# A change to a kernel

A Trainium2 kernel in Tile. Each change is traced through the code before it is run; then its result is given, and at the end why.

## The inputs

From the reference program:

~~~python
D_MODEL = 1024
BATCH = 1
SEQ = 1024
DEPTH = 2
CHUNK = 64
Q_BLOCK = 128
FOX_HEADS = 8
FOX_HEAD_DIM = 64
FOX_WIDTH = FOX_HEADS * FOX_HEAD_DIM
POOL_WINDOWS = (2, 4, 8, 16)
POOL_GROUPS = len(POOL_WINDOWS)
POOL_WIDTH = D_MODEL - FOX_WIDTH
POOL_GROUP_DIM = POOL_WIDTH // POOL_GROUPS
EVEN_IN_WIDTH = 3 * FOX_WIDTH + FOX_HEADS + POOL_WIDTH
LRU_WIDTH = D_MODEL
LRU_HEADS = 4
LRU_HEAD_DIM = LRU_WIDTH // LRU_HEADS
CONV_WIDTH = 4
LRU_C = 8.0
D_FF = -(-8 * D_MODEL // (3 * 256)) * 256
RMS_EPS = 1e-6
DEPTH_2 = 1
MLSTM_HEADS = 4
MLSTM_WIDTH = D_MODEL
MLSTM_HEAD_DIM = MLSTM_WIDTH // MLSTM_HEADS
MLSTM_CHUNK = 128
S5_WIDTH = D_MODEL // 2
S5_GROUP = 16
S5_GROUPS = S5_WIDTH // S5_GROUP
S5_STATE = 64
DT_MIN = 0.001
DT_MAX = 0.1
N_BRANCHES = 2
NORM_EPS = 1e-6
IN_TOTAL = 3 * MLSTM_WIDTH + 2 * MLSTM_HEADS + 2 * S5_WIDTH + N_BRANCHES * D_MODEL
_first_inputs = second_inputs
_narrow_inputs = second_inputs
_drawn_inputs = setup_inputs
def setup_inputs(seed=0):
    out = dict(first_inputs(seed))
    for name, value in second_inputs(seed + 1).items():
        if name != "x":
            out[name + "_2"] = value
    return out
def setup_inputs(seed=0):
    import zlib
    import numpy as np
    out = dict(_drawn_inputs(seed))
    spreads = {}
    factors = {'od_b_a': 22.238, 'od_b_x': 8.0, 'b_i_2': 3.681, 'b_glu_2': 2.885}
    for name, (base, spread) in spreads.items():
        noise = np.random.default_rng([zlib.crc32(name.encode()), seed]).standard_normal(out[name].shape)
        drawn = base * np.exp(spread * noise) if base else spread * noise
        out[name] = __import__('jax').numpy.asarray(drawn.astype(out[name].dtype))
    for name, factor in factors.items():
        out[name] = (out[name] * factor).astype(out[name].dtype)
    return out
~~~

## The kernel

This version passes the check below. Parts that the changes do not touch are left out, as marked.

~~~python
from contextlib import ExitStack
import numpy as np
import concourse.bass as bass
import concourse.tile as tile
from concourse import mybir
from concourse._compat import with_exitstack
from concourse.masks import make_identity
F32 = mybir.dt.float32
F32R = mybir.dt.float32r
BF16 = mybir.dt.bfloat16
AF = mybir.ActivationFunctionType
ALU = mybir.AluOpType
AX = mybir.AxisListType
PSUM = bass.MemoryType.PSUM
D = 1024
NT = 8
T = 512
NH = 2
FFT = 22
EPS = 1e-6
NEG = -1e30
GATE, UP, DOWN = 0, 22, 0
I32 = mybir.dt.int32
PI = 3.141592653589793
MAGIC = 12582912.0
def f(ap):
    return ap.bitcast(F32)
class Model:
    def __init__(self, ctx, tc, io, slots=29, nraw=3, nwsp=4, nt2=14):
        self.tc, self.nc, self.io = tc, tc.nc, io
        nc = self.nc
        P = lambda name, bufs=1, **k: ctx.enter_context(tc.tile_pool(name=name, bufs=bufs, **k))
# ... lines 33 to 36 left out
        self.dp = P("dram", space=bass.MemoryType.DRAM)
        c = self.cp
        self.ident = c.tile([128, 128], F32, name="ident")
        make_identity(nc, self.ident)
        self.ones2 = c.tile([128, 2], F32, name="ones2")
        nc.vector.memset(self.ones2, 1.0)
        self.pv = c.tile([128, io["pv"].shape[1]], F32, name="pvt")
        nc.sync.dma_start(self.pv, io["pv"])
        self.setup()
    bg = None
    def tick(self, n=1):
        for _ in range(n):
            if self.bg is not None and next(self.bg, StopIteration) is StopIteration:
                self.bg = None
    def drain(self):
        while self.bg is not None:
            self.tick()
    def setup(self):
        pass
    def col(self, name, k, n=1):
        o = self.io["pvmap"][name] + k
        return self.pv[:, o:o + n]
    def _t(self, shape, dt, tag, bufs, name):
        return self.p.tile(list(shape), dt, tag=tag, bufs=bufs, name=name)
    def t4(self, name, shape=(128, 2, T), dt=F32R):
        return self._t(shape, dt, "t4", self.nslots, name)
    def t2(self, name, shape=(128, T), dt=F32, tag="t2", bufs=None):
        return self._t(shape, dt, tag, bufs or self.nt2, name)
    def small(self, name, shape, dt=F32, bufs=2):
        return self._t(shape, dt, name, bufs, name)
    def ps(self, name, shape=(128, T), dt=F32):
        return self.pp.tile(list(shape), dt, tag="ps", bufs=6, name=name)
    def pn(self, name, shape=(128, T), dt=F32):
        return self.pp.tile(list(shape), dt, tag="pn", bufs=2, name=name)
    def wtile(self, src):
        nc = self.nc
        nk = src.shape[1]
        raw = self.p.tile([128, 8, 128], F32, tag="raw", bufs=self.nraw, name="raw")
        nc.sync.dma_start(raw[:, :nk], src)
        sp = self.p.tile([128, 2, 8, 128], F32R, tag="wsp", bufs=self.nwsp, name="wsp")
        s = raw[:, :nk]
        nc.gpsimd.tensor_scalar(sp[:, 0, :nk], s, 1.0, 0.0, ALU.mult, ALU.add)
        nc.vector.tensor_tensor(sp[:, 1, :nk], s, f(sp[:, 0, :nk]), ALU.subtract)
        return sp
    def wpair(self, arr, c, ks=slice(None)):
        return [self.wtile(arr[2 * c + i][:, ks]) for i in range(2)]
    def mm3(self, ps, sp, xs, ks=None, wk0=0):
        nc = self.nc
        n = len(xs)
        for k in range(n):
            h, l = sp[:, 0, wk0 + k], sp[:, 1, wk0 + k]
            nc.tensor.matmul(ps, h, xs[k][:, 0], start=k == 0, stop=False)
            nc.tensor.matmul(ps, h, xs[k][:, 1], start=False, stop=False)
            nc.tensor.matmul(ps, l, xs[k][:, 0], start=False, stop=k == n - 1)
    def split(self, src, name, scale=1.0, dst=None):
        nc = self.nc
        t = dst if dst is not None else self.t4(name)
        nc.scalar.activation(t[:, 0], src, AF.Copy, scale=scale)
        if scale == 1.0:
            nc.vector.tensor_tensor(t[:, 1], src, f(t[:, 0]), ALU.subtract)
        else:
            nc.vector.scalar_tensor_tensor(t[:, 1], src, scale, f(t[:, 0]), ALU.mult, ALU.subtract)
        return t
    def sumsq(self, xs):
        acc = None
        for x in xs:
            for i in range(2):
                acc = self.sumsq_step(acc, x[:, i])
        return acc
    def sumsq_step(self, acc, src):
        nc = self.nc
        q = self.t2("sq", tag="sq", bufs=2)
        nc.scalar.activation(q, src, AF.Square)
        if acc is not None:
            nc.vector.tensor_tensor(q, q, acc, ALU.add)
        return q
    def colsum(self, ss):
        pst = self.pn("sst")
        for b in range(4):
            self.nc.tensor.matmul(pst[:, 2 * b:2 * b + 2], ss[:, 128 * b:128 * b + 128], self.ones2, start=True, stop=True)
        return pst
    def rstd(self, ss, inv_n, eps=EPS):
        nc = self.nc
        pst = self.colsum(ss)
        v = self.small("nv", [128, 4])
        nc.vector.tensor_scalar(v, pst[:, 0:8:2], inv_n, eps, ALU.mult, ALU.add)
        s = self.small("nsq", [128, 4])
        nc.scalar.activation(s, v, AF.Sqrt)
        r = self.small("nr", [128, 4], bufs=4)
        nc.vector.reciprocal(r, s)
        t = self.small("nt", [128, 4])
        nc.vector.tensor_tensor(t, v, r, ALU.mult)
        nc.vector.tensor_tensor(t, t, r, ALU.mult)
        nc.vector.tensor_scalar(t, t, -0.5, 1.5, ALU.mult, ALU.add)
        nc.vector.tensor_tensor(r, r, t, ALU.mult)
        return r
    def bcast(self, r):
        pb = self.pn("rb")
        for b in range(4):
            self.nc.tensor.transpose(pb[:, 128 * b:128 * b + 128], r[:, b:b + 1].to_broadcast([128, 128]), self.ident)
        return pb
    def norm_apply(self, x, r, gname, gi):
        nc = self.nc
        pb = self.bcast(r)
        out = []
        for k in range(NT):
            hf = self.t2("hf", tag="hf", bufs=2)
            nc.vector.scalar_tensor_tensor(hf, x[k // 2][:, k % 2], self.col(gname, gi * NT + k), pb, ALU.mult, ALU.mult)
            out.append(self.split(hf, "xs"))
        return out
    def residual(self, x, m, ss, gname, gi):
        nc = self.nc
        pb = self.bcast(self.rstd(ss, 1.0 / D))
        s2 = None
        for k in range(NT):
            mf = self.t2("mf", tag="hf", bufs=2)
            nc.vector.scalar_tensor_tensor(mf, m[k // 2][:, k % 2], self.col(gname, gi * NT + k), pb, ALU.mult, ALU.mult)
            xa = x[k // 2][:, k % 2]
            nc.vector.tensor_tensor(xa, xa, mf, ALU.add)
            s2 = self.sumsq_step(s2, xa)
        return s2
    def proj_out(self, w, xs):
        nc = self.nc
        m, ss = [], None
        for c in range(4):
            mt = self.t4("m", dt=F32)
            for i, sp in enumerate(self.wpair(w, c)):
                ps = self.ps("po")
                self.mm3(ps, sp, xs)
                nc.scalar.activation(mt[:, i], ps, AF.Copy)
                ss = self.sumsq_step(ss, mt[:, i])
            m.append(mt)
        return m, ss
    def ffn(self, xs, l, hook=None, groups=(6, 6, 4, 6)):
        nc, io = self.nc, self.io
        m = [self.t4("macc", dt=F32) for _ in range(4)]
        ss = None
# ... lines 174 to 192 left out
                    pd = self.ps("pd")
# ... lines 194 to 203 left out
        return m, ss
    def load_x(self, src):
        x = []
        for k in range(4):
            t = self.t4("x", dt=F32)
            self.nc.sync.dma_start(t, src[256 * k:256 * k + 256].rearrange("(i p) t -> p i t", p=128))
            x.append(t)
        return x
    def store_x(self, dst, x):
        for k in range(4):
            self.nc.sync.dma_start(dst[256 * k:256 * k + 256].rearrange("(i p) t -> p i t", p=128), x[k])
# ... lines 215 to 218 left out
        nc.scalar.activation(e, e, AF.Exp, scale=-1.0)
# ... lines 220 to 232 left out
    def setup_l1(self):
# ... lines 234 to 238 left out
        self.sp4 = c.tile([128, NT], F32, name="sp4")
        self.nsp4 = c.tile([128, NT], F32, name="nsp4")
        self.hba = c.tile([128, NT], F32, name="hba")
        self.hbx = c.tile([128, NT], F32, name="hbx")
# ... lines 243 to 247 left out
        self.l1_halo = c.tile([128, NT, 3], F32, name="l1h")
        self.l1_carry = c.tile([128, NT], F32, name="l1c")
    def conv4(self, ps, wname, bname, k, halo, first, last, name):
        nc = self.nc
        w = lambda i: self.col(wname, i * NT + k)
        y = self.t2(name)
        nc.scalar.activation(y, ps, AF.Identity, scale=w(3), bias=self.col(bname, k))
# ... lines 255 to 262 left out
    def gelu2(self, ps, name, shape=(128, T)):
        nc = self.nc
        t = self.t2(name, shape)
        nc.scalar.activation(t, ps, AF.Square)
        nc.gpsimd.tensor_scalar(t, t, 0.044715, 1.0, ALU.mult, ALU.add)
        nc.vector.tensor_tensor(t, t, ps, ALU.mult)
        nc.scalar.activation(t, t, AF.Tanh, scale=0.7978845608028654)
        nc.vector.scalar_tensor_tensor(t, t, 1.0, ps, ALU.add, ALU.mult)
        return t
    def odd(self, xs, h):
        nc, io = self.nc, self.io
        out = []
        for hd in range(4):
            xc, xcs = [], []
            for i, sp in enumerate(self.wpair(io["od_in"], 4 + hd)):
# ... lines 278 to 282 left out
                xcs.append(self.split(y, "xcs"))
            wax = self.wpair(io["od_ax"], hd)
            gate = self.wpair(io["od_in"], hd)
            for i in range(2):
                k = 2 * hd + i
                pr = self.ps("pr")
                self.mm3(pr, wax[i], xcs, wk0=0)
                a = self.t2("ra")
                nc.scalar.activation(a, pr, AF.Tanh, scale=0.5, bias=self.hba[:, k:k + 1])
                s4, n4 = self.sp4[:, k:k + 1], self.nsp4[:, k:k + 1]
                ty = self.t2("rt")
                nc.scalar.activation(ty, a, AF.Tanh, scale=s4, bias=s4)
                nc.scalar.activation(a, a, AF.Exp, scale=n4, bias=n4)
                e = self.t2("re")
                nc.scalar.activation(e, a, AF.Square)
                nc.vector.scalar_tensor_tensor(e, e, 1.0, ty, ALU.add, ALU.mult)
                nc.scalar.activation(e, e, AF.Sqrt, scale=0.25)
                pi = self.ps("pi")
                self.mm3(pi, wax[i], xcs, wk0=2)
                nc.scalar.activation(ty, pi, AF.Tanh, scale=0.5, bias=self.hbx[:, k:k + 1])
                nc.vector.scalar_tensor_tensor(ty, ty, 1.0, xc[i], ALU.add, ALU.mult)
                nc.vector.tensor_tensor(ty, ty, e, ALU.mult)
                hs = self.t2("rh")
                nc.vector.tensor_tensor_scan(hs, a, ty, 0.0 if h == 0 else self.l1_carry[:, k:k + 1], ALU.mult, ALU.add)
                if h < NH - 1:
                    nc.vector.tensor_copy(self.l1_carry[:, k:k + 1], hs[:, T - 1:])
                pg = self.ps("pg")
                self.mm3(pg, gate[i], xs)
                t = self.gelu2(pg, "gl")
                nc.vector.tensor_tensor(t, t, hs, ALU.mult)
                out.append(self.split(t, "yo", 0.5))
        return out
    def setup_l0(self):
        nc, c = self.nc, self.cp
        self.ident_bf = c.tile([128, 128], BF16, name="ident_bf")
        nc.vector.tensor_copy(self.ident_bf, self.ident)
        self.mt = c.tile([128, 512], BF16, name="mask_t")
        nc.vector.memset(self.mt, 0.0)
        ms = self.t2("mask_f", [128, 128])
        nc.vector.memset(ms, 0.0)
        nc.gpsimd.affine_select(ms, ms, pattern=[[-1, 128]], compare_op=ALU.is_ge, fill=NEG, base=0, channel_multiplier=1)
        nc.vector.tensor_copy(self.mt[:, 384:], ms)
        ms = self.t2("mask_f", [128, 128])
        nc.vector.memset(ms, 0.0)
        nc.gpsimd.affine_select(ms, ms, pattern=[[1, 128]], compare_op=ALU.is_ge, fill=NEG, base=0, channel_multiplier=-1)
        self.ms = c.tile([128, 128], BF16, name="mask_s")
        nc.vector.tensor_copy(self.ms, ms)
        self.sel = c.tile([128, 192], F32R, name="sel")
        nc.vector.memset(f(self.sel), 0.0)
        nc.vector.memset(f(self.sel[:, 64:128]), 1.0)
        self.pcnt = c.tile([128, 4, 16], F32, name="pcnt")
        for g in range(4):
            w = 2 << g
            for t in range(w):
                nc.gpsimd.memset(self.pcnt[:, g, t:t + 1], 1.0 / (t + 1))
        self.phalo = c.tile([128, 4, 16], F32, name="phalo")
        self.f_carry = c.tile([8, 1], F32, name="f_carry")
        self.xsd = [self.dp.tile([128, NT, 2, T], F32, name=f"xsd{h}") for h in range(NH)]
        self.cd = self.dp.tile([8, 2, NH * T], F32, name="cd")
    def xs_store(self, xs, h):
        for k in range(NT):
            self.nc.sync.dma_start(self.xsd[h][:, k], f(xs[k]))
    def xs_load(self, h):
        out = []
        for k in range(NT):
            t = self.t4("xs")
            self.nc.sync.dma_start(f(t), self.xsd[h][:, k])
            out.append(t)
        return out
    def wcols(self, src, name, nk=8, n=8):
        nc = self.nc
        raw = self.small(name + "r", [128, nk, n])
        nc.sync.dma_start(raw, src)
        sp = self.small(name, [128, 2, nk, n], F32R)
        nc.scalar.activation(sp[:, 0], raw, AF.Copy)
        nc.vector.tensor_tensor(sp[:, 1], raw, f(sp[:, 0]), ALU.subtract)
        return sp
    def log_sigmoid(self, x, shape):
        nc = self.nc
        l = self.log1p_exp(x, shape)
        nc.vector.scalar_tensor_tensor(l, x, 0.0, l, ALU.min, ALU.subtract)
        return l
    def rows8(self, xs, w, bias):
        nc = self.nc
        sp = self.wcols(w, "w8")
        pf = self.pn("pf")
        self.mm3(pf[:8], sp, xs)
        fs = self.t2("fs")
        nc.scalar.activation(fs[:8], pf[:8], AF.Identity, bias=bias)
        pt = self.pn("pft")
        for b in range(4):
            nc.tensor.transpose(pt[:, 8 * b:8 * b + 8], fs[:8, 128 * b:128 * b + 128], self.ident[:8, :8])
        x = self.small("fx", [128, 32])
        nc.vector.tensor_copy(x, pt[:, :32])
        return x
    def forget(self, xs, h):
        nc = self.nc
        x = self.rows8(xs, self.io["ev_f"], self.col("ev_b_f", 0)[:8])
        lf = self.log_sigmoid(x, [128, 32])
        pc = self.pn("pc")
        for b in range(4):
            nc.tensor.transpose(pc[:8, 128 * b:128 * b + 128], lf[:, 8 * b:8 * b + 8], self.ident)
        cs = self.t2("cs")
        nc.vector.tensor_tensor_scan(cs[:8], self.ones2[:8, :1].to_broadcast([8, T]), pc[:8], 0.0 if h == 0 else self.f_carry, ALU.mult, ALU.add)
        if h < NH - 1:
            nc.vector.tensor_copy(self.f_carry, cs[:8, T - 1:])
        cc = self.t4("cc")
        nc.scalar.activation(cc[:8, 0], cs[:8], AF.Copy, scale=-1.0)
        nc.vector.scalar_tensor_tensor(cc[:8, 1], cs[:8], -1.0, f(cc[:8, 0]), ALU.mult, ALU.subtract)
        nc.sync.dma_start(self.cd[:, :, h * T:h * T + T], f(cc[:8]))
    def alloc_k(self):
        nc = self.nc
        ka = [self.t4("ka", [128, NH * T]) for _ in range(4)]
        kl = [self.t4("kl", [128, NH * T]) for _ in range(4)]
        for t in ka:
            nc.vector.memset(f(t[64:96]), 1.0)
            nc.vector.memset(f(t[96:128]), 0.0)
        return ka, kl
    def attn_proj(self, xs, g, h, K, V):
        nc, io = self.nc, self.io
        ka, kl = K
        c0 = h * T
        wq = self.wpair(io["ev_in"], g)
        Q = []
        for i in range(2):
            ps = self.ps("pq")
            self.mm3(ps, wq[i], xs)
            for e in range(2):
                src = ps[64 * e:64 * e + 64]
                q = self.t4("q")
                nc.vector.memset(f(q[64:96, 0]), 0.0)
                nc.vector.memset(f(q[96:128, 0]), 1.0)
                nc.scalar.activation(q[:64, 0], src, AF.Copy, scale=0.125)
                nc.scalar.activation(q[:64, 1], src, AF.Copy, scale=0.125)
                nc.vector.scalar_tensor_tensor(q[64:128, 1], src, 0.125, f(q[:64, 0]), ALU.mult, ALU.subtract)
                Q.append(q)
        wk = self.wpair(io["ev_in"], 2 + g)
        for i in range(2):
            ps = self.ps("pk")
            self.mm3(ps, wk[i], xs)
            for e in range(2):
                src = ps[64 * e:64 * e + 64]
                a, l = ka[2 * i + e][:, c0:c0 + T], kl[2 * i + e][:, c0:c0 + T]
                nc.scalar.activation(a[:64], src, AF.Copy)
                nc.scalar.activation(l[64:128], src, AF.Copy)
                nc.vector.tensor_tensor(l[:64], src, f(a[:64]), ALU.subtract)
        for e in range(4):
            nc.sync.dma_start(f(ka[e][96:98, c0:c0 + T]), self.cd[4 * g + e, :, c0:c0 + T])
        wv = self.wpair(io["ev_in"], 4 + g)
        vt = []
        for i in range(2):
            ps = self.ps("pv")
            self.mm3(ps, wv[i], xs)
            vf = self.t2("vf")
            nc.scalar.activation(vf, ps, AF.Copy)
            vt.append(vf)
        for b in range(4):
            v = self.t2("v", [128, 4, 2, 64], F32R)
            pt = self.ps("pvt", [128, 256])
            for i in range(2):
                nc.tensor.transpose(pt[:, 128 * i:128 * i + 128], vt[i][:, 128 * b:128 * b + 128], self.ident)
            pt = pt.rearrange("p (e d) -> p e d", d=64)
            nc.scalar.activation(v[:, :, 0], pt, AF.Copy)
            nc.vector.tensor_tensor(v[:, :, 1], pt, f(v[:, :, 0]), ALU.subtract)
            V.append(v)
        return Q
    def attn_max(self, Q, K, h):
        nc = self.nc
        ka = K[0]
        for e in range(4):
            mx = self.small("mx", [128, 2, 4])
            for b in range(4):
                for ch in range(h + 1):
                    w = T if ch < h else 128 * b + 128
                    pm = self.ps("pm")
                    nc.tensor.matmul(pm[:, :w], Q[e][:, 0, 128 * b:128 * b + 128], ka[e][:, ch * T:ch * T + w], start=True, stop=True)
                    if ch < h:
                        nc.vector.tensor_reduce(mx[:, ch, b:b + 1], pm[:, :w], AX.X, ALU.max)
                    else:
                        junk = self.small("junk", [128, T], BF16, bufs=1)
                        nc.vector.tensor_tensor_reduce(out=junk[:, :w], in0=pm[:, :w], in1=self.mt[:, T - w:], op0=ALU.add, op1=ALU.max,
                                                       scale=1.0, scalar=NEG, accum_out=mx[:, ch, b:b + 1])
            if h:
                nc.vector.tensor_tensor(mx[:, 0], mx[:, 0], mx[:, 1], ALU.max)
            pt = self.pn("pmt")
            nc.tensor.transpose(pt[:4, :128], mx[:, 0], self.ident)
            nm = self.small("nm", [4, 128], F32R)
            nc.scalar.activation(nm, pt[:4, :128], AF.Copy, scale=-1.0)
            nc.sync.dma_start(f(Q[e][64:65, 0, :]).rearrange("p (b t) -> p b t", b=4), f(nm))
    def attn(self, Q, K, V, h, out):
        nc = self.nc
        ka, kl = K
        n = 4 * h + 4
        for e in range(4):
            po = self.pn("pout")
            acc = None
            for j in range(n):
                t0 = max(0, j - 4 * h) * 128
                w = T - t0
                px = self.ps("px")[:, :w]
                sb = slice(128 * j, 128 * j + 128)
                nc.tensor.matmul(px, ka[e][:, sb], Q[e][:, 0, t0:], start=True, stop=False)
                nc.tensor.matmul(px, kl[e][:, sb], Q[e][:, 1, t0:], start=False, stop=j < 4 * h)
                if j >= 4 * h:
                    nc.tensor.matmul(px[:, :128], self.ident_bf, self.ms, start=False, stop=True)
                p = self.t2("p")[:, :w]
                nc.scalar.activation(p, px, AF.Exp)
                P = self.t4("P")[:, :, :w]
                nc.scalar.activation(P[:, 0], p, AF.Copy)
                nc.vector.tensor_tensor(P[:, 1], p, f(P[:, 0]), ALU.subtract)
                hi = lambda **k: nc.tensor.matmul(po[:, t0:], V[j][:, e].rearrange("p a d -> p (a d)"), P[:, 0], **k)
                lo = lambda **k: nc.tensor.matmul(po[:64, t0:], V[j][:, e, 0], P[:, 1], **k)
                if j == 0:
                    hi(start=True, stop=False)
                    lo(start=False, stop=False)
                else:
                    lo(start=False, stop=False)
                    hi(start=False, stop=j == n - 1)
                if acc is None:
                    acc = p
                else:
                    nc.gpsimd.tensor_tensor(acc[:, t0:], acc[:, t0:], p, ALU.add)
            if e % 2 == 0:
                of = self.t2("of")
                pd = self.pn("pden")
            ac = self.split(acc, "acc")
            r0 = 64 * (e % 2)
            sel = self.sel[:, 64 - r0:192 - r0]
            nc.tensor.matmul(pd, sel, ac[:, 0], start=e % 2 == 0, stop=False)
            nc.tensor.matmul(pd, sel, ac[:, 1], start=False, stop=e % 2 == 1)
            tl = self.t2("tl")
            nc.scalar.activation(tl[:64], po[64:128], AF.Copy)
            nc.vector.tensor_tensor(of[r0:r0 + 64], po[:64], tl[:64], ALU.add)
            if e % 2:
                rec = self.t2("rec")
                nc.vector.reciprocal(rec, pd)
                nc.vector.tensor_tensor(of, of, rec, ALU.mult)
                out.append(self.split(of, "ao"))
    def pool(self, xs, h, out):
        nc, io = self.nc, self.io
        pw = self.wtile(io["ev_pw"])
        for c in range(2):
            for i, sp in enumerate(self.wpair(io["ev_in"], 6 + c)):
                g = 2 * c + i
                w = 2 << g
                ps = self.ps("pu")
                self.mm3(ps, sp, xs)
                u = self.t4("u", [128, T + 16], F32)
                if h == 0:
                    nc.gpsimd.memset(u[:, :16], 0.0)
                else:
                    nc.vector.tensor_copy(u[:, :16], self.phalo[:, g])
                nc.scalar.activation(u[:, 16:], ps, AF.Copy)
                if h < NH - 1:
                    nc.vector.tensor_copy(self.phalo[:, g], u[:, T:])
                s, lo = u, 0
                k = 1
                while k < w:
                    s2 = self.t4("us", [128, T + 16], F32)
                    lo += k
                    nc.vector.tensor_tensor(s2[:, lo:], s[:, lo:], s[:, lo - k:T + 16 - k], ALU.add)
                    s = s2
                    k *= 2
                if h == 0:
                    nc.vector.tensor_tensor(s[:, 16:16 + w], s[:, 16:16 + w], self.pcnt[:, g, :w], ALU.mult)
                    nc.vector.tensor_scalar(s[:, 16 + w:], s[:, 16 + w:], 1.0 / w, None, ALU.mult)
                    nc.vector.tensor_tensor(s[:, 16:], s[:, 16:], u[:, 16:], ALU.subtract)
                else:
                    nc.vector.scalar_tensor_tensor(s[:, 16:], s[:, 16:], 1.0 / w, u[:, 16:], ALU.mult, ALU.subtract)
                pl = self.split(s[:, 16:], "pl")
                pp = self.ps("pp")
                self.mm3(pp, pw, [pl], wk0=g)
                pf = self.t2("pf")
                nc.scalar.activation(pf, pp, AF.Copy, scale=self.col("ev_pool_scale", g))
                out.append(self.split(pf, "pout"))
    def even(self, xs_fn):
        out = [[], []]
        for g in range(2):
            K, V = self.alloc_k(), []
            Q = [None, None]
            for h in range(NH):
                if g == 0:
                    xs = xs_fn(h)
                    self.xs_store(xs, h)
                    self.forget(xs, h)
                else:
                    xs = self.xs_load(h)
                Q[h] = self.attn_proj(xs, g, h, K, V)
                self.attn_max(Q[h], K, h)
            for h in range(NH):
                self.attn(Q[h], K, V, h, out[h])
        for h in range(NH):
            self.pool(self.xs_load(h), h, out[h])
        return out
    def setup_b2(self):
        nc, c = self.nc, self.cp
        self.hskip = c.tile([128, NT], F32, name="hskip")
        self.hhg = c.tile([128, NT], F32, name="hhg")
        self.hbglu = c.tile([128, 4], F32, name="hbglu")
        for t, n, w in ((self.hskip, "skip_a_2", 8), (self.hhg, "head_g_2", 8), (self.hbglu, "b_glu_2", 4)):
            nc.vector.tensor_scalar(t, self.col(n, 0, w), 0.5, None, ALU.mult)
        self.c_halo = c.tile([128, NT, 3], F32, name="c_halo")
        self.m_carry = c.tile([4, 1], F32, name="m_carry")
        self.ncol = c.tile([128, 4, 2, 2], F32R, name="ncol")
        self.ones_r = c.tile([128, 128], F32R, name="ones_r")
        nc.vector.memset(f(self.ones_r), 1.0)
        self.halfpi = c.tile([128, 1], F32, name="halfpi")
        nc.vector.memset(self.halfpi, PI / 2)
        d = self.dp.tile
        self.mrow = [d([4, 3, T], F32, name=f"mrow{h}") for h in range(NH)]
        self.cst = [d([128, 2, 2, 256], F32, name=f"cst{i}") for i in range(4)]
        self.s5w = [d([128, 2, 2, 128], F32, name=f"s5w{g}") for g in range(16)]
        self.s5o = [d([128, 2, 2, 128], F32, name=f"s5o{g}") for g in range(16)]
        self.s5k = [d([128, 2, 128], F32, name=f"s5k{g}") for g in range(16)]
        self.s5r = [d([128, 2, 256], F32, name=f"s5r{g}") for g in range(16)]
        self.ubd = [d([128, 2, 4, 256], F32, name=f"ubd{k}") for k in range(4)]
        self.yd = [d([128, 4, 256], F32, name=f"yd{k}") for k in range(4)]
        self.oad = [d([128, NT, 2, T], F32, name=f"oad{h}") for h in range(NH)]
        self.xres = [d([D, T], F32, name=f"xres{h}") for h in range(NH)]
        self.rho4 = c.tile([128, 16], F32, name="rho4")
    def exp_acc(self, x):
        nc = self.nc
        S = [128, 16]
        k, r, p = (self.small("sx" + s, S) for s in "krp")
        nc.vector.tensor_scalar(k, x, 1.4426950408889634, -150.0, ALU.mult, ALU.max)
        nc.vector.tensor_scalar(k, k, 130.0, MAGIC, ALU.min, ALU.add)
        nc.vector.tensor_scalar(k, k, MAGIC, None, ALU.subtract)
        nc.vector.scalar_tensor_tensor(r, k, -0.693359375, x, ALU.mult, ALU.add)
        nc.vector.scalar_tensor_tensor(r, k, 2.12194440e-4, r, ALU.mult, ALU.add)
# ... lines 612 to 621 left out
    def cmul(self, o, a, b, tmp, eng=None):
        e = eng or self.nc.vector
        e.tensor_tensor(tmp[0], a[0], b[0], ALU.mult)
        e.tensor_tensor(tmp[1], a[1], b[1], ALU.mult)
        e.tensor_tensor(tmp[0], tmp[0], tmp[1], ALU.subtract)
        e.tensor_tensor(tmp[1], a[0], b[1], ALU.mult)
        e.tensor_tensor(o[1], a[1], b[0], ALU.mult)
        e.tensor_tensor(o[1], o[1], tmp[1], ALU.add)
        e.tensor_copy(o[0], tmp[0])
    def s5_tables(self):
        nc, io = self.nc, self.io
        S = [128, 16]
        V, G = nc.vector, nc.gpsimd
        big = self.t4("s5c", [128, 64, 16], F32)
        used = [0]
        def sm(n):
            used[0] += 1
            return big[:, used[0] - 1]
# ... lines 640 to 652 left out
        t0, t1 = sm("t0"), sm("t1")
# ... lines 654 to 666 left out
        nc.scalar.activation(cs, t1, AF.Sin, scale=-1.0, bias=self.halfpi)
# ... lines 668 to 677 left out
        E = [(sm(f"er{k}"), sm(f"ei{k}")) for k in range(8)]
# ... lines 679 to 709 left out
        GT = 4
        for g0 in range(0, 16, GT):
            B = self.t4("s5B", [128, 4, GT, 16], F32)
            nc.sync.dma_start(B, io["s5_bc"][:, :, g0:g0 + GT])
            W = self.t2("s5W", [128, 2, GT, 4, 16])
            X = self.t4("s5E", [128, 2, GT, 5, 16], F32)
# ... lines 716 to 761 left out
        for g0 in range(0, 16, 2):
            R = self.t4("s5R", [128, 2, 2, 256], F32)
# ... lines 764 to 782 left out
    def s5_in(self, xs, h):
        nc, io = self.nc, self.io
        for c in range(2):
            for i, sp in enumerate(self.wpair(io["w2_in"], 12 + c)):
                ps = self.ps("pub")
                self.mm3(ps, sp, xs)
                v = ps.rearrange("p (b j) -> p j b", j=4)
                u = self.t4("ub", [128, 2, 4, 128])
                nc.scalar.activation(u[:, 0], v, AF.Copy)
                nc.vector.tensor_tensor(u[:, 1], v, f(u[:, 0]), ALU.subtract)
                nc.sync.dma_start(self.ubd[2 * c + i][:, :, :, 128 * h:128 * h + 128], f(u))
    def s5_main(self):
        nc = self.nc
        V, G = nc.vector, nc.gpsimd
        for gt in range(16):
            k, q = gt // 4, 32 * (gt % 4)
            UW = self.t4("s5UW", [128, 2, 512])
            U = UW[:, 0].rearrange("p (l b) -> p l b", l=2)
            W = UW[:, 1].rearrange("p (c l m) -> p c l m", c=2, l=2)
# ... lines 802 to 804 left out
            RM = self.t4("s5RM", [128, 2, 2, 256], F32)
# ... lines 806 to 833 left out
            OK = self.t4("s5OK", [128, 2, 512])
            O = OK[:, 0].rearrange("p (c l m) -> p c l m", c=2, l=2)
            K = OK[:, 1, :256].rearrange("p (l m) -> p l m", l=2)
# ... lines 837 to 852 left out
    def mgates(self, xs, h):
        nc = self.nc
        V = nc.vector
# ... lines 856 to 867 left out
        A = self.t2("mA")
# ... lines 869 to 872 left out
        ac = self.small("macol", [128, 4, 4])
        V.tensor_copy(ac, pa[:, :16].rearrange("p (b e) -> p b e", e=4))
        M = self.t2("mM")
# ... lines 876 to 886 left out
    def mhead(self, xs, ac, hd, h):
        nc, io = self.nc, self.io
        V, G = nc.vector, nc.gpsimd
        rb = self.t4("mrb", [128, 2, T], F32)
        nc.sync.dma_start(rb, self.mrow[h][hd:hd + 1, 0:2].to_broadcast([128, 2, T]))
        if h:
# ... lines 893 to 895 left out
            C = self.t4("mC", [128, 2, 2, 256])
# ... lines 897 to 912 left out
        kf, vf = [], []
# ... lines 914 to 948 left out
        pd = self.pn("mpd")
# ... lines 950 to 964 left out
        for j in range(4):
# ... lines 966 to 977 left out
            S = self.t4("mS")[:, :, :w]
# ... lines 979 to 1004 left out
        ss = None
# ... lines 1006 to 1028 left out
    def mkeys(self, hd, kf, ac, rb):
        nc = self.nc
        G = nc.gpsimd
# ... lines 1032 to 1046 left out
    def mstate(self, hd, kw, acc, vs):
        nc = self.nc
        V = nc.vector
        C = self.t4("mCw", [128, 2, 2, 256])
# ... lines 1051 to 1063 left out
    def merge(self, xs, oa, h):
        nc, io = self.nc, self.io
        V, G = nc.vector, nc.gpsimd
        yn, ys = [], []
        for k in range(4):
            t = self.t2("y5", [128, 4, 128])
            nc.sync.dma_start(t, self.yd[k][:, :, 128 * h:128 * h + 128])
            y = self.t2("y5n")
            G.tensor_scalar(y.rearrange("p (b i) -> p i b", i=4), t, 1.0, 0.0, ALU.mult, ALU.add)
            yn.append(y)
            ys.append(self.split(y, "y5s", 0.5))
        yb = []
        for c in range(2):
            wz = self.wpair(io["w2_in"], 14 + c)
            wg = self.wpair(io["w2_glu"], c)
            for i in range(2):
                k = 2 * c + i
                ps = self.ps("pzb")
                self.mm3(ps, wz[i], xs)
                z = self.t2("zb")
                nc.scalar.activation(z, ps, AF.Tanh, scale=0.5)
                V.scalar_tensor_tensor(z, z, 1.0, ps, ALU.add, ALU.mult)
                pg = self.ps("pgl")
                self.mm3(pg, wg[i], ys)
                t = self.t2("glu")
                nc.scalar.activation(t, pg, AF.Tanh, scale=0.5, bias=self.hbglu[:, k:k + 1])
                V.scalar_tensor_tensor(t, t, 1.0, yn[k], ALU.add, ALU.mult)
                V.tensor_tensor(t, t, z, ALU.mult)
                yb.append(self.split(t, "yb", 0.125))
        out = []
        for c in range(4):
            w1, wa = self.wpair(io["w2_in"], 16 + c), self.wpair(io["w2_ao"], c)
            pr = []
            for i in range(2):
                ps = self.ps("pg1")
                self.mm3(ps, w1[i], xs)
                t = self.t2("g1")
                nc.scalar.activation(t, ps, AF.Tanh, scale=0.5)
                pa = self.ps("pya")
                self.mm3(pa, wa[i], oa)
                V.scalar_tensor_tensor(t, t, 1.0, pa, ALU.add, ALU.mult)
                pr.append(t)
            w2, wb = self.wpair(io["w2_in"], 20 + c), self.wpair(io["w2_bo"], c)
            for i in range(2):
                ps = self.ps("pg2")
                self.mm3(ps, w2[i], xs)
                t = self.t2("g2")
                nc.scalar.activation(t, ps, AF.Tanh, scale=0.5)
                pb = self.ps("pyb")
                self.mm3(pb, wb[i], yb)
                V.scalar_tensor_tensor(t, t, 1.0, pb, ALU.add, ALU.mult)
                V.tensor_tensor(t, t, pr[i], ALU.add)
                out.append(self.split(t, "mrg", 0.5))
        return out
    def block2(self, xs_fn, x_fn, out_fn):
        io = self.io
        xs = [None, None]
        for h in range(NH):
            xs[h] = xs_fn(h)
            self.s5_in(xs[h], h)
            if h:
                self.xs_store(xs[h], h)
        self.bg = self.s5_main()
        for h in range(NH):
            if h:
                xs[h] = self.xs_load(h)
            ac = self.mgates(xs[h], h)
            for hd in range(4):
                for i, t in enumerate(self.mhead(xs[h], ac, hd, h)):
                    self.nc.sync.dma_start(self.oad[h][:, 2 * hd + i], f(t))
            self.drain()
            oa = []
            for k in range(NT):
                oa.append(self.t4("oa"))
                self.nc.sync.dma_start(f(oa[k]), self.oad[h][:, k])
            mg = self.merge(xs[h], oa, h)
            m, ss = self.proj_out(io["w2_o"], mg)
            x = x_fn(h)
            self.residual(x, m, ss, "norm_post_g_2", 0)
            out_fn(h, x)
    def run(self, out):
        io = self.io
        x, r, xs = [None, None], [None, None], [None, None]
        def load(h):
            return self.load_x(io["x"][:, h * T:h * T + T])
        def first(h):
            t = load(h)
            return self.norm_apply(t, self.rstd(self.sumsq(t), 1.0 / D), "mix_pre_g", 0)
        def finish(h, m, ss, g, l):
            r[h] = self.rstd(self.residual(x[h], m, ss, g, l), 1.0 / D)
        y = self.even(first)
        for h in range(NH):
            m, ss = self.proj_out(io["ev_out"], y[h])
            x[h] = load(h)
            finish(h, m, ss, "mix_post_g", 0)
        self.bg = self.s5_tables()
        xs[0] = self.norm_apply(x[0], r[0], "ffn_pre_g", 0)
        for l in range(2):
            nxt = ("mix_pre_g", 1) if l == 0 else ("norm_pre_g_2", 0)
            if l:
                for h in range(NH):
                    y = self.odd(xs[h], h)
                    g = ("mix_pre_g", 1) if h == 0 else ("ffn_pre_g", 1)
                    xs[1 - h] = self.norm_apply(x[1 - h], r[1 - h], *g)
                    m, ss = self.proj_out(io["od_out"], y)
                    finish(h, m, ss, "mix_post_g", 1)
            for h in range(NH):
                g = ("ffn_pre_g", l) if h == 0 else nxt
                def hook():
                    xs[1 - h] = self.norm_apply(x[1 - h], r[1 - h], *g)
                groups = (2, 4, 4, 4, 4, 4) if l == 0 else (6, 6, 4, 6)
                m, ss = self.ffn(xs[h], l, hook, groups)
                finish(h, m, ss, "ffn_post_g", l)
            self.drain()
        def second(h):
            self.store_x(self.xres[h], x[h])
            return xs[0] if h == 0 else self.norm_apply(x[1], r[1], "norm_pre_g_2", 0)
        def emit(h, t):
            self.store_x(out[:, h * T:h * T + T], t)
        self.block2(second, lambda h: self.load_x(self.xres[h]), emit)
@with_exitstack
def tile_model(ctx: ExitStack, tc: tile.TileContext, io, out):
    net = Model(ctx, tc, io)
    net.setup_l0()
    net.setup_l1()
    net.setup_b2()
    net.run(out)
def _blocks(w, c=128):
    k, n = w.shape
    return np.ascontiguousarray(w.reshape(k // 128, 128, n // c, c).transpose(2, 1, 0, 3))
def _pack(vecs):
    cols, m, o = [], {}, 0
    for name, v in vecs:
        a = np.asarray(v).reshape(-1, 128).T
        cols.append(a); m[name] = o; o += a.shape[1]
    return np.ascontiguousarray(np.concatenate(cols, 1)), m
def _layout(i):
# ... lines 1201 to 1203 left out
    V = [(n, a[n]) for n in ("mix_pre_g", "mix_post_g", "ffn_pre_g", "ffn_post_g", "ev_pool_scale", "od_conv_w", "od_conv_b", "od_b_a", "od_b_x", "od_lam",
         "norm_pre_g_2", "conv_w_2", "conv_b_2", "head_g_2", "skip_a_2", "b_glu_2", "norm_post_g_2")]
    z = lambda v: np.concatenate([v.reshape(-1), np.zeros(128 - v.size, v.dtype)])
    V += [("ev_b_f", z(a["ev_b_f"])), ("b_if_2", z(np.concatenate([a["b_i_2"], a["b_f_2"]], 1)))]
    sl = lambda v: v.reshape(16, 2, 64).transpose(1, 2, 0).reshape(128, 16)
    s4 = lambda v: v.reshape(16, 2, 64, 16).transpose(1, 2, 0, 3).reshape(128, 16, 16)
    cols = {"s5_lr": sl(a["lam_re_2"][0]), "s5_li": sl(a["lam_im_2"][0]), "s5_ld": sl(np.repeat(a["log_dt_2"][0][:, None], 64, 1)),
            "s5_d": np.tile(a["D_skip_2"][0].reshape(16, 32).T, (4, 1))}
# ... lines 1212 to 1227 left out
def kernel(**inputs):
# ... lines 1229 to 1233 left out
    arrays, io = {}, {"pvmap": pvmap}
    for name, a in lay.items():
        arrays[f"in_{name}_dram"] = a
        io[name] = nc.dram_tensor(f"in_{name}_dram", a.shape, mybir.dt.from_np(a.dtype), kind="ExternalInput").ap()
    out = nc.dram_tensor("out_0_dram", (D, NH * T), F32, kind="ExternalOutput").ap()
# ... lines 1239 to 1243 left out
~~~

## The check

Each version is built for the chip and then run in the instruction-level simulator with its race detector on. The run must end, and the outputs must be finite and agree with the reference within bounds. A version can fail by a data race, a semaphore race, a deadlock, NaN or inf, wrong values, a read of memory that it has not written, or a refusal by the build. The simulator fills memory that was never written with NaN and refuses most reads of bytes that still belong to an earlier tile. Tile gives a tile its slot at its first write; tiles of one tag take their slots in the order in which the code first writes them, while other ready work may be reordered; a deadlock over slots is found when the kernel is built. The race detector takes semaphore waits and drains, with what follows from them, as order. Queue order serves between TensorE's matmuls and transposes, except in the row-tile case below; on another engine it does not order a compute instruction's write after an earlier compute instruction's read, whatever the distance. It also counts as data races, when nothing orders them, two engines on one PSUM bank and 32-partition quadrant, reads included; two matmuls from different row tiles of one tiling mode into one bank and quadrant; and two Pool instructions in which different Q7 cores both read or both write the same 16 partitions, the cores being counted from each operand's start partition. A wait on an engine's compute instruction covers its earlier compute instructions. Most reads of SBUF or PSUM bytes last written under another tensor's name are refused, padding included.

## Change 1, to the kernel above

~~~diff
--- before.py
+++ after.py
@@ -390,78 +390,64 @@
         nc.scalar.activation(cc[:8, 0], cs[:8], AF.Copy, scale=-1.0)
         nc.vector.scalar_tensor_tensor(cc[:8, 1], cs[:8], -1.0, f(cc[:8, 0]), ALU.mult, ALU.subtract)
         nc.sync.dma_start(self.cd[:, :, h * T:h * T + T], f(cc[:8]))
-    def alloc_k(self):
-        nc = self.nc
-        ka = [self.t4("ka", [128, NH * T]) for _ in range(4)]
-        kl = [self.t4("kl", [128, NH * T]) for _ in range(4)]
-        for t in ka:
-            nc.vector.memset(f(t[64:96]), 1.0)
-            nc.vector.memset(f(t[96:128]), 0.0)
-        return ka, kl
-    def attn_proj(self, xs, g, h, K, V):
+    def attn_proj(self, xs, g, h):
         nc, io = self.nc, self.io
-        ka, kl = K
         c0 = h * T
-        wq = self.wpair(io["ev_in"], g)
-        Q = []
-        for i in range(2):
-            ps = self.ps("pq")
-            self.mm3(ps, wq[i], xs)
-            for e in range(2):
-                src = ps[64 * e:64 * e + 64]
-                q = self.t4("q")
-                nc.vector.memset(f(q[64:96, 0]), 0.0)
-                nc.vector.memset(f(q[96:128, 0]), 1.0)
-                nc.scalar.activation(q[:64, 0], src, AF.Copy, scale=0.125)
-                nc.scalar.activation(q[:64, 1], src, AF.Copy, scale=0.125)
-                nc.vector.scalar_tensor_tensor(q[64:128, 1], src, 0.125, f(q[:64, 0]), ALU.mult, ALU.subtract)
-                Q.append(q)
-        wk = self.wpair(io["ev_in"], 2 + g)
-        for i in range(2):
-            ps = self.ps("pk")
-            self.mm3(ps, wk[i], xs)
-            for e in range(2):
-                src = ps[64 * e:64 * e + 64]
-                a, l = ka[2 * i + e][:, c0:c0 + T], kl[2 * i + e][:, c0:c0 + T]
-                nc.scalar.activation(a[:64], src, AF.Copy)
-                nc.scalar.activation(l[64:128], src, AF.Copy)
-                nc.vector.tensor_tensor(l[:64], src, f(a[:64]), ALU.subtract)
-        for e in range(4):
-            nc.sync.dma_start(f(ka[e][96:98, c0:c0 + T]), self.cd[4 * g + e, :, c0:c0 + T])
-        wv = self.wpair(io["ev_in"], 4 + g)
-        vt = []
-        for i in range(2):
-            ps = self.ps("pv")
-            self.mm3(ps, wv[i], xs)
-            vf = self.t2("vf")
-            nc.scalar.activation(vf, ps, AF.Copy)
-            vt.append(vf)
+        ps = self.ps("pk")
+        self.mm3(ps, self.wtile(io["ev_in"][4 + g]), xs)
+        K, Q = [], []
+        for e in range(2):
+            src = ps[64 * e:64 * e + 64]
+            k = self.t4("k")
+            nc.gpsimd.memset(f(k[64:96, 0]), 1.0)
+            nc.gpsimd.memset(f(k[96:128, 0]), 0.0)
+            nc.scalar.activation(k[:64, 0], src, AF.Copy)
+            nc.scalar.activation(k[64:128, 1], src, AF.Copy)
+            nc.vector.tensor_tensor(k[:64, 1], src, f(k[:64, 0]), ALU.subtract)
+            nc.sync.dma_start(f(k[96:98, 0]), self.cd[2 * g + e, :, c0:c0 + T])
+            K.append(k)
+        yield
+        ps = self.ps("pq")
+        self.mm3(ps, self.wtile(io["ev_in"][g]), xs)
+        for e in range(2):
+            src = ps[64 * e:64 * e + 64]
+            q = self.t4("q")
+            nc.gpsimd.memset(f(q[64:96, 0]), 0.0)
+            nc.gpsimd.memset(f(q[96:128, 0]), 1.0)
+            nc.scalar.activation(q[:64, 0], src, AF.Copy, scale=0.125)
+            nc.scalar.activation(q[:64, 1], src, AF.Copy, scale=0.125)
+            nc.vector.scalar_tensor_tensor(q[64:128, 1], src, 0.125, f(q[:64, 0]), ALU.mult, ALU.subtract)
+            Q.append(q)
+        yield
+        ps = self.ps("pv")
+        self.mm3(ps, self.wtile(io["ev_in"][8 + g]), xs)
+        vf = self.t2("vf")
+        nc.scalar.activation(vf, ps, AF.Copy)
+        pt = self.ps("pvt")
         for b in range(4):
-            v = self.t2("v", [128, 4, 2, 64], F32R)
-            pt = self.ps("pvt", [128, 256])
-            for i in range(2):
-                nc.tensor.transpose(pt[:, 128 * i:128 * i + 128], vt[i][:, 128 * b:128 * b + 128], self.ident)
-            pt = pt.rearrange("p (e d) -> p e d", d=64)
-            nc.scalar.activation(v[:, :, 0], pt, AF.Copy)
-            nc.vector.tensor_tensor(v[:, :, 1], pt, f(v[:, :, 0]), ALU.subtract)
-            V.append(v)
-        return Q
-    def attn_max(self, Q, K, h):
-        nc = self.nc
-        ka = K[0]
-        for e in range(4):
+            nc.tensor.transpose(pt[:, 128 * b:128 * b + 128], vf[:, 128 * b:128 * b + 128], self.ident)
+        v = self.t4("v", [128, 8, 2, 64])
+        pt = pt.rearrange("p (a d) -> p a d", d=64)
+        nc.scalar.activation(v[:, :, 0], pt, AF.Copy)
+        nc.vector.tensor_tensor(v[:, :, 1], pt, f(v[:, :, 0]), ALU.subtract)
+        self.kqv = (K, Q, v)
+        yield
+    def attn(self, Q, KV, h, out):
+        nc = self.nc
+        for e in range(2):
             mx = self.small("mx", [128, 2, 4])
             for b in range(4):
                 for ch in range(h + 1):
                     w = T if ch < h else 128 * b + 128
                     pm = self.ps("pm")
-                    nc.tensor.matmul(pm[:, :w], Q[e][:, 0, 128 * b:128 * b + 128], ka[e][:, ch * T:ch * T + w], start=True, stop=True)
+                    nc.tensor.matmul(pm[:, :w], Q[e][:, 0, 128 * b:128 * b + 128], KV[ch][0][e][:, 0, :w], start=True, stop=True)
                     if ch < h:
                         nc.vector.tensor_reduce(mx[:, ch, b:b + 1], pm[:, :w], AX.X, ALU.max)
                     else:
                         junk = self.small("junk", [128, T], BF16, bufs=1)
                         nc.vector.tensor_tensor_reduce(out=junk[:, :w], in0=pm[:, :w], in1=self.mt[:, T - w:], op0=ALU.add, op1=ALU.max,
                                                        scale=1.0, scalar=NEG, accum_out=mx[:, ch, b:b + 1])
+                yield
             if h:
                 nc.vector.tensor_tensor(mx[:, 0], mx[:, 0], mx[:, 1], ALU.max)
             pt = self.pn("pmt")
@@ -469,20 +455,21 @@
             nm = self.small("nm", [4, 128], F32R)
             nc.scalar.activation(nm, pt[:4, :128], AF.Copy, scale=-1.0)
             nc.sync.dma_start(f(Q[e][64:65, 0, :]).rearrange("p (b t) -> p b t", b=4), f(nm))
-    def attn(self, Q, K, V, h, out):
-        nc = self.nc
-        ka, kl = K
         n = 4 * h + 4
-        for e in range(4):
+        of = self.t2("of")
+        pd = self.pn("pden")
+        for e in range(2):
             po = self.pn("pout")
             acc = None
             for j in range(n):
+                kt, v = KV[j // 4]
+                kt, jj = kt[e], j % 4
                 t0 = max(0, j - 4 * h) * 128
                 w = T - t0
                 px = self.ps("px")[:, :w]
-                sb = slice(128 * j, 128 * j + 128)
-                nc.tensor.matmul(px, ka[e][:, sb], Q[e][:, 0, t0:], start=True, stop=False)
-                nc.tensor.matmul(px, kl[e][:, sb], Q[e][:, 1, t0:], start=False, stop=j < 4 * h)
+                sb = slice(128 * jj, 128 * jj + 128)
+                nc.tensor.matmul(px, kt[:, 0, sb], Q[e][:, 0, t0:], start=True, stop=False)
+                nc.tensor.matmul(px, kt[:, 1, sb], Q[e][:, 1, t0:], start=False, stop=j < 4 * h)
                 if j >= 4 * h:
                     nc.tensor.matmul(px[:, :128], self.ident_bf, self.ms, start=False, stop=True)
                 p = self.t2("p")[:, :w]
@@ -490,8 +477,9 @@
                 P = self.t4("P")[:, :, :w]
                 nc.scalar.activation(P[:, 0], p, AF.Copy)
                 nc.vector.tensor_tensor(P[:, 1], p, f(P[:, 0]), ALU.subtract)
-                hi = lambda **k: nc.tensor.matmul(po[:, t0:], V[j][:, e].rearrange("p a d -> p (a d)"), P[:, 0], **k)
-                lo = lambda **k: nc.tensor.matmul(po[:64, t0:], V[j][:, e, 0], P[:, 1], **k)
+                vj = v[:, 2 * jj + e]
+                hi = lambda **k: nc.tensor.matmul(po[:, t0:], vj.rearrange("p a d -> p (a d)"), P[:, 0], **k)
+                lo = lambda **k: nc.tensor.matmul(po[:64, t0:], vj[:, 0], P[:, 1], **k)
                 if j == 0:
                     hi(start=True, stop=False)
                     lo(start=False, stop=False)
@@ -502,27 +490,27 @@
                     acc = p
                 else:
                     nc.gpsimd.tensor_tensor(acc[:, t0:], acc[:, t0:], p, ALU.add)
-            if e % 2 == 0:
-                of = self.t2("of")
-                pd = self.pn("pden")
+                yield
             ac = self.split(acc, "acc")
-            r0 = 64 * (e % 2)
+            r0 = 64 * e
             sel = self.sel[:, 64 - r0:192 - r0]
-            nc.tensor.matmul(pd, sel, ac[:, 0], start=e % 2 == 0, stop=False)
-            nc.tensor.matmul(pd, sel, ac[:, 1], start=False, stop=e % 2 == 1)
+            nc.tensor.matmul(pd, sel, ac[:, 0], start=e == 0, stop=False)
+            nc.tensor.matmul(pd, sel, ac[:, 1], start=False, stop=e == 1)
             tl = self.t2("tl")
             nc.scalar.activation(tl[:64], po[64:128], AF.Copy)
             nc.vector.tensor_tensor(of[r0:r0 + 64], po[:64], tl[:64], ALU.add)
-            if e % 2:
-                rec = self.t2("rec")
-                nc.vector.reciprocal(rec, pd)
-                nc.vector.tensor_tensor(of, of, rec, ALU.mult)
-                out.append(self.split(of, "ao"))
+            yield
+        rec = self.t2("rec")
+        nc.vector.reciprocal(rec, pd)
+        nc.vector.tensor_tensor(of, of, rec, ALU.mult)
+        out.append(self.split(of, "ao"))
+        yield
     def pool(self, xs, h, out):
         nc, io = self.nc, self.io
         pw = self.wtile(io["ev_pw"])
         for c in range(2):
             for i, sp in enumerate(self.wpair(io["ev_in"], 6 + c)):
+                self.tick(self.TA)
                 g = 2 * c + i
                 w = 2 << g
                 ps = self.ps("pu")
@@ -555,25 +543,21 @@
                 pf = self.t2("pf")
                 nc.scalar.activation(pf, pp, AF.Copy, scale=self.col("ev_pool_scale", g))
                 out.append(self.split(pf, "pout"))
-    def even(self, xs_fn):
-        out = [[], []]
-        for g in range(2):
-            K, V = self.alloc_k(), []
-            Q = [None, None]
-            for h in range(NH):
-                if g == 0:
-                    xs = xs_fn(h)
-                    self.xs_store(xs, h)
-                    self.forget(xs, h)
-                else:
-                    xs = self.xs_load(h)
-                Q[h] = self.attn_proj(xs, g, h, K, V)
-                self.attn_max(Q[h], K, h)
-            for h in range(NH):
-                self.attn(Q[h], K, V, h, out[h])
-        for h in range(NH):
-            self.pool(self.xs_load(h), h, out[h])
-        return out
+    def even(self, xs, h, kv):
+        out = []
+        self.forget(xs, h)
+        for g in range(4):
+            for _ in self.attn_proj(xs, g, h):
+                self.tick(self.TA)
+            self.drain()
+            K, Q, v = self.kqv
+            kv.setdefault(g, []).append((K, v))
+            self.bg = self.attn(Q, kv[g], h, out)
+        pool = []
+        self.pool(xs, h, pool)
+        self.drain()
+        return out + pool
+    TA = 8
     def setup_b2(self):
         nc, c = self.nc, self.cp
         self.hskip = c.tile([128, NT], F32, name="hskip")
@@ -1131,9 +1115,9 @@
             for hd in range(4):
                 for i, t in enumerate(self.mhead(xs[h], ac, hd, h)):
                     self.nc.sync.dma_start(self.oad[h][:, 2 * hd + i], f(t))
-            self.drain()
             oa = []
             for k in range(NT):
+                self.drain() if k == 0 else None
                 oa.append(self.t4("oa"))
                 self.nc.sync.dma_start(f(oa[k]), self.oad[h][:, k])
             mg = self.merge(xs[h], oa, h)
@@ -1151,9 +1135,13 @@
             return self.norm_apply(t, self.rstd(self.sumsq(t), 1.0 / D), "mix_pre_g", 0)
         def finish(h, m, ss, g, l):
             r[h] = self.rstd(self.residual(x[h], m, ss, g, l), 1.0 / D)
-        y = self.even(first)
+        kv = {}
+        xs[0] = first(0)
         for h in range(NH):
-            m, ss = self.proj_out(io["ev_out"], y[h])
+            y = self.even(xs[h], h, kv)
+            if h == 0:
+                xs[1] = first(1)
+            m, ss = self.proj_out(io["ev_out"], y)
             x[h] = load(h)
             finish(h, m, ss, "mix_post_g", 0)
         self.bg = self.s5_tables()
~~~

### Trace

1. The diff in order.
- `alloc_k` goes; K was eight `[128, 1024]` t4 tiles per group.
- `attn_proj` becomes a generator for two heads: per call, two `k`, two `q` and one `v` t4 tile; weight blocks `4 + g`, `g`, `8 + g`; `cd[2 * g + e]`; PSUM tag `ps`; Pool memsets; V moves from t2 to t4.
- `attn` absorbs `attn_max`, reads `KV[ch][0][e]`, and yields between pieces; `of` (t2) and `pden` (`pn`) are opened before its e loop.
- `pool` ticks `TA = 8` per window.
- `even` handles one half, keeps `kv[g]` across halves, and makes `attn` of group g the background of group g+1 or of the pool.
- `block2`: the drain moves inside the loop at k == 0.
- `run`: `first(0)`, `even(0)`, `first(1)`, `proj_out`, `load`, `finish`, then `even(1)`.

2. Indices. Old `wpair(arr, c)` took blocks 2c and 2c+1, so K was 4..7 and V 8..11 over both groups. New `4 + g` and `8 + g` with g = 0..3 name the same blocks; Q is 0..3. `cd[2 * g + e]` covers heads 0..7. `v` is `[128, 8, 2, 64]`, whose dim 1 is 2*b + e, and the reader uses `2 * jj + e`. The `ao` order is heads 0-1, 2-3, 4-5, 6-7, then four pool tiles, as `proj_out` had. These agree.

3. Are all K and Q rows written before use? For `k[:, 0]`: rows 0-63 by ScalarE, 64-95 and 96-127 by Pool, 96-97 then by DMA. `k[:, 1]`: 0-63 Vector, 64-127 ScalarE. `q[:, 0]`: 0-63, 64-95, 96-127, then row 64 by the `nm` DMA; `q[:, 1]` both halves. The Pool memsets touch SBUF only, on disjoint partitions. Tile orders the DMA after the memset because it overlaps. Nothing unwritten is read.

4. PSUM. In `attn`, both `pmt` tiles (e = 0 and e = 1) come before `pd`, since the maximum loop ends first. Then `pd` stays open with one `pout` at a time: two `pn` buffers, enough. Nothing in `attn_proj` or `pool` takes a `pn` while this runs; `forget` does, but after the preceding `drain`. `ps` tiles are consumed before each yield. `pvt` is `[128, 512]` fp32, 2 KiB, one bank. The open `pd` group has a bank to itself, so its cleared bits are not disturbed, which the Trainium skill's "PSUM — Partial Sum Buffer" requires. Closed.

5. Slots of tag t4. `slots=29` is the default, `Model(ctx, tc, io)` passes none; the assignment to `self.nslots` is in the left-out lines of `__init__`. Each slot is 4 KiB, and V now competes here too. Does h = 0 fit? xs is 8. By the pool, K and V of four groups are 12, Q of group 3 is 2, `ao` 3: 25. The first window adds `u` and one `us`: 27, and ends with one `pout`: 26. The second window needs `u`, two `us`: 29 at its peak, then `pl` once the first `us` is free: 29. The third tick finishes `attn` (8 + 10 + 1 = 19 yields against 24 ticks), so Q goes and the fourth `ao` comes: xs 8, kv 12, ao 4, pout 2 = 26. The third window again peaks at 29. In the fourth, the last `mm3` frees xs before `u` chains. h = 0 fits.

6. `first(1)`: kv 12 and y 8 are 20, x is 4, giving 24. `norm_apply` writes two `xs` per freed `x`: peaks 25, 26, 27, 28, end 28. It fits.

7. `proj_out` of h = 0: 28 live, `m` 0 makes 29. Does `m` 1 hang, as y is still read by c = 3? The matmuls of c = 1, 2, 3 need six `ps` tiles, and tag `ps` has six buffers once the two of c = 0 are evacuated. TensorE work does not need `m` 1, so it can be scheduled first; the last matmul frees all 8 y tiles, and `m` 1 gets a slot. This does not force a cycle. Then kv 12, xs[1] 8, m 4, x[0] 4 = 28; `residual` frees m, leaving 24.

8. `even(xs[1], 1, kv)`. `forget` takes `cc`, 25, and returns it after its DMA: 24. Those 24 are:
- kv of h = 0: 4 groups times (2 k + 1 v) = 12, each read by `attn` at h = 1 through `KV[0]`;
- xs[1]: 8, read by every projection up to group 3 and by the pool;
- x[0]: 4, read by `norm_apply(x[0], r[0], ...)` after the loop over h.

Group 0 then writes k, k (26), q, q (28), v (29). All 29 slots are held. `self.bg` was None throughout, so `tick` did nothing, and `self.bg = self.attn(Q, kv[0], 1, out)` only creates the generator; no instruction of it exists yet.

9. Group 1: `for _ in self.attn_proj(xs, g, h)` runs the generator to its first `yield` before the first tick. There `k = self.t4("k")` and `nc.gpsimd.memset(f(k[64:96, 0]), 1.0)` are a first write that needs slot 30. Can any of the 29 be freed first?
- Group 0's k, q, v and kv[0] of h = 0 are released after `attn` for group 0, whose `P = self.t4("P")` is written later in code under the same tag, hence queued behind this `k`.
- kv[1..3] wait for later `attn` calls, which also need P.
- xs[1] waits for projections of groups 1, 2, 3 and the pool. Running matmuls ahead does not help: the later Q, V and group 2, 3 PSUM tiles exceed six `ps` buffers and, but for `pv`, their evacuations write t4 tiles behind this `k`; the attention `pm` tiles join the same tag.
- x[0] waits for `norm_apply`, whose `xs` are t4 tiles written still later.

No release is reachable: a cycle. Even with a few more slots, group 1's two `k`, two `q` and one P would bring 34 against 29.

10. Remaining places. The `block2` line still drains at k == 0 before `oa` is taken, the same point. t2 holds `of`, acc, `p`, `vf` and small temporaries well under 14. No new semaphore is written by hand.

11. Weighing. The tight spots at h = 0 (steps 5 to 7) do not force a failure. The certain one is step 9: the 30th t4 tile at h = 1, group 1, on every order of the other work. It is found when the kernel is built, before any value is computed. The forecast is a deadlock over slots; the only reserve is the unseen line that sets `nslots`.

Verdict before the run: it deadlocks (chance of passing: 4 in 100).

### Result

The version deadlocked.

~~~text
DeadlockException: Deadlock detected!
Tile wsp_3383 (needed by I-3384, InstTensorScalarPtr from kernel.py::78) is waiting for a slot of tag 'wsp' (without tag= or offset=, a tile's tag is its name) of pool 'work' (bufs=4); all of that tag's slots are held by wsp_2871, wsp_2979, wsp_3121, wsp_3275.
Tile raw_3681 (needed by I-3682, InstDMACopy from kernel.py::75) is waiting for a slot of tag 'raw' (without tag= or offset=, a tile's tag is its name) of pool 'work' (bufs=3); all of that tag's slots are held by raw_3381, raw_3523, raw_3676.
Tile P_2628 (needed by I-2629, InstActivation from kernel.py::478) is waiting for a slot of tag 't4' of pool 'work' (bufs=29); all of that tag's slots are held by k_1162, k_1169, k_2375, k_2494, k_2501, k_582, k_589, k_872, k_879, q_2418, q_2602, q_2608, v_1103, v_1393, v_2461, v_549, v_813, x_2174, x_2176, x_2178, x_2180, xs_1861, xs_1866, xs_1871, xs_1876, xs_1881, xs_1886, xs_1891, xs_1896.
Tile px_2818 (needed by I-2819, InstMatmult from kernel.py::471) is waiting for a slot of tag 'ps' of pool 'psum' (bufs=6); all of that tag's slots are held by pvt_2746, px_2763, px_2773, px_2784, px_2795, px_2806.
If the tiles on a line above must be live at the same time, raise bufs= for their tag or give some of them another tag.
  line 1227, in kernel: with tile.TileContext(nc) as tc:
~~~

## Trying a fix

Step 9 counted this shortage of tag 't4'. All 29 slots are held, and P_2628, the first P of group 0 at h = 1, gets none. Score matmuls running ahead freed four for k_2494, k_2501, q_2602 and q_2608. The repair here is to stop later groups' h = 0 K and V occupying slots.

~~~diff
--- before.py
+++ after.py
@@ -340,4 +340,19 @@
         self.xsd = [self.dp.tile([128, NT, 2, T], F32, name=f"xsd{h}") for h in range(NH)]
         self.cd = self.dp.tile([8, 2, NH * T], F32, name="cd")
+        self.kd = [self.dp.tile([128, 2, 2, T], F32, name=f"kd{g}") for g in range(4)]
+        self.vd = [self.dp.tile([128, 8, 2, 64], F32, name=f"vd{g}") for g in range(4)]
+    def kv_store(self, g, K, v):
+        for e in range(2):
+            self.nc.sync.dma_start(self.kd[g][:, e], f(K[e]))
+        self.nc.sync.dma_start(self.vd[g], f(v))
+    def kv_load(self, g):
+        K = []
+        for e in range(2):
+            k = self.t4("k")
+            self.nc.sync.dma_start(f(k), self.kd[g][:, e])
+            K.append(k)
+        v = self.t4("v", [128, 8, 2, 64])
+        self.nc.sync.dma_start(f(v), self.vd[g])
+        return K, v
     def xs_store(self, xs, h):
         for k in range(NT):
@@ -544,5 +559,5 @@
                 nc.scalar.activation(pf, pp, AF.Copy, scale=self.col("ev_pool_scale", g))
                 out.append(self.split(pf, "pout"))
-    def even(self, xs, h, kv):
+    def even(self, xs, h):
         out = []
         self.forget(xs, h)
@@ -552,6 +567,10 @@
             self.drain()
             K, Q, v = self.kqv
-            kv.setdefault(g, []).append((K, v))
-            self.bg = self.attn(Q, kv[g], h, out)
+            if h == 0:
+                self.kv_store(g, K, v)
+                kv = [(K, v)]
+            else:
+                kv = [self.kv_load(g), (K, v)]
+            self.bg = self.attn(Q, kv, h, out)
         pool = []
         self.pool(xs, h, pool)
@@ -1136,8 +1155,7 @@
         def finish(h, m, ss, g, l):
             r[h] = self.rstd(self.residual(x[h], m, ss, g, l), 1.0 / D)
-        kv = {}
         xs[0] = first(0)
         for h in range(NH):
-            y = self.even(xs[h], h, kv)
+            y = self.even(xs[h], h)
             if h == 0:
                 xs[1] = first(1)
~~~

At h = 1, in code order, group 3's projection peaks at xs 8, x[0] 4, attention 8, new tiles 5, ao 2 and P 1: 28. The third pool window also reaches 28 of 29. Background attention and the half-by-half order stay. Stored tiles are wholly written, and the copies use the float32 view. The margin is one slot; races or wrong values that the deadlock hid are the remaining risk. Chance of passing: 80 in 100.

The patched version passed the check.

The pass confirms that storing K and V in DRAM removes the cycle. The projections still overlap the attention, so the patch cures the fault and gives up only the residency of the first half's K and V in SBUF. In the forecast "28" is too high twice: in code order, group 3's projection peaks at 27 and the third pool window at 23, as finished heads have released tiles. The margin in that stretch is therefore two slots, not one. It was not run on a chip.

## Why change 1 failed

Same-tag tiles take slots in the order of their first writes, a rule that the check states. A slot whose last reader needs a later tile of that tag cannot come free for it. Before the change, `alloc_k` held one group's K at a time, V lay in `t2`, and a group's attention stood in the code before the next group's projection. The change writes group 1's two `k` and two `q` before group 0's first `P`, so they take the four slots that come free. The patched version enters the second half with 12 `t4` tiles instead of 24.

On a chip. The build stops while the instructions are being ordered, so no program exists and nothing reaches a chip.

The trace in hindsight. Step 8's 24 held tiles, filled to 29 by group 0, decided it.

Step 9 is false in "No release is reachable" and in letting the first group 1 `k` fail: group 1's two `k` and two `q` got slots. The tile that waits is number 34 by the same count (24 + 5 + 4 + 1), with four released. Its first bullet is false for group 0's `k` and `q`: their last readers are `px` matmuls, not the matmuls that read `P`. Step 9 overlooked that `px` matmuls need `ps` buffers and no `t4` slot.

Step 11 repeats it: "The certain one is step 9: the 30th t4 tile".

Step 5's two counts of 29 for the second window are too high, which changes nothing in the verdict. In code order they are 28 and 27: the second tick has finished head 0 of group 3, whose `q` is free, and `u` is free as well when `pl` is written.

The result bears out steps 6 and 7: xs[1] and x[0] are in place and no `m` remains. `bufs=29` confirms the slot count taken from the default, its assignment in `__init__` being left out.

To carry over. When a change keeps tiles of a shared tag across loop trips, add them to everything else live at the later trip and include the consumer's own transient tile. Before naming the tile that stalls, check which releases need only matmuls that write another tag.
